# A change to a kernel

A Trainium2 kernel in raw Bass. Each change is traced through the code before it is run; then its result is given, and at the end why.

## The inputs

From the reference program:

~~~python
D_MODEL = 1024
BATCH = 1
SEQ = 256
DEPTH = 2
N_A_LAYERS = DEPTH // 2
N_B_LAYERS = DEPTH - N_A_LAYERS
QB = 128
DA_HEAD_DIM = 64
DA_HEADS = D_MODEL // (2 * DA_HEAD_DIM)
DA_QK = DA_HEADS * 2 * DA_HEAD_DIM
DA_V = DA_HEADS * 2 * DA_HEAD_DIM
DA_IN = 2 * DA_QK + DA_V + DA_V
LAMBDA_INIT = tuple(0.8 - 0.6 * math.exp(-0.3 * l) for l in range(N_A_LAYERS))
SB_HEAD_DIM = 64
SB_HEADS = D_MODEL // SB_HEAD_DIM
SB_W = SB_HEADS * SB_HEAD_DIM
SB_IN = SB_W + SB_W
ROPE_THETA = 500000.0
ROT_DIM = DA_HEAD_DIM // 4
RMS_EPS = 1e-6
N_AB_LAYERS = (DEPTH + 1) // 2
N_C_LAYERS = DEPTH // 2
M_HEADS = 4
M_QK_DIM = 64
M_V_DIM = 128
M_CHUNK = 64
GATE_SOFTCAP = 15.0
G_HEADS = 4
G_K_DIM = 128
G_V_DIM = 128
G_CHUNK = 64
SHORT_CONV = 4
C_HEADS = 8
C_K_DIM = D_MODEL // C_HEADS
C_V_DIM = D_MODEL // C_HEADS
C_CHUNK = 32
D_FF = 2816
FFN_CONV = 3
EPS = 1e-6
M_QK = M_HEADS * M_QK_DIM
M_V = M_HEADS * M_V_DIM
G_QK = G_HEADS * G_K_DIM
G_V = G_HEADS * G_V_DIM
def setup_inputs(seed=0):
    out = dict(first_inputs(seed))
    for name, value in second_inputs(seed + 1).items():
        if name != "x":
            out[name + "_2"] = value
    return out
def setup_inputs(seed=0):
    import zlib
    import numpy as np
    out = dict(_drawn_inputs(seed))
    spreads = {}
    factors = {'a_q_norm': 3.567,
     'a_k_norm': 3.083,
     'a_lk2': 8.0,
     'a_subln': 2.781,
     'kv_norm': 4.094,
     'b_norm': 3.904,
     'norm_gains_2': 3.275,
     'ab_m_norm_2': 8.0,
     'ab_g_a_log_2': 8.0,
     'ab_g_dt_bias_2': 3.098,
     'ab_g_norm_2': 8.0,
     'c_lb_logits_2': 8.0,
     'c_norm_2': 8.0,
     'ffn_conv_b_2': 8.0}
    for name, (base, spread) in spreads.items():
        noise = np.random.default_rng([zlib.crc32(name.encode()), seed]).standard_normal(out[name].shape)
        drawn = base * np.exp(spread * noise) if base else spread * noise
        out[name] = __import__('jax').numpy.asarray(drawn.astype(out[name].dtype))
    for name, factor in factors.items():
        out[name] = (out[name] * factor).astype(out[name].dtype)
    return out
~~~

## The kernel

This version passes the check below. Parts that the changes do not touch are left out, as marked.

~~~python
# ... lines 1 to 3 stand in the diff
from concourse import mybir
F32 = mybir.dt.float32
F32R = mybir.dt.float32r
I32 = mybir.dt.int32
ALU = mybir.AluOpType
ACT = mybir.ActivationFunctionType
AX = mybir.AxisListType
P = 128
D = 1024
S = 256
ST = S // P
KT = D // P
NC = 512
EPS = 1e-6
DA_HEADS, DA_DIM = 8, 64
SB_HEADS, SB_DIM = 16, 64
M_HEADS, G_HEADS, C_HEADS = 4, 4, 8
D_FF = 2816
FT = D_FF // P
LAMBDA_INIT = 0.8 - 0.6 * math.exp(-0.3 * 0)
ROPE_THETA, ROT = 500000.0, 16
LEVELS = [1, 2, 4, 8, 16, 32, 64]
NEG = -1.0e30
PK = 2
PIECE = PK * NC
RAW, SPLIT, AHEAD = 6, 3, 2
SCR = 13312
AB_MQK, AB_MV, AB_MO, AB_MG, AB_GQKV, AB_GG, AB_GAB = 0, 512, 1024, 1536, 1544, 3080, 3592
ROW = {}
def _rows():
# ... lines 34 to 41 left out
    for l in range(2):
        for i, name in enumerate(("tap0", "tap1", "tap2", "bias")):
            ROW[f"{name}_{l}"] = (2 + 2 * l + i // 2) * P + (i % 2) * 2 * FT
_rows()
ROW_COUNTS = [105, 48, 88, 88, 88, 88]
# ... lines 47 to 59 stand in the diff
    def put(name, value):
        at, n = CONST[name]
        t[:, at:at + n] = value
    put("ident", r == c)
    put("upper", r <= c)
    put("after", r > c)
# ... lines 66 to 75 left out
    half = ROT // 2
# ... lines 77 to 92 left out
        self.queue, self.done, self.value = queue, nc.alloc_semaphore(f"{name}_done"), {}
# ... lines 94 to 96 left out
    def mark(self, *step):
        self.count += 1
        if step:
            self.value[step] = self.count
        return 1
    def also(self, *step):
        self.value[step] = self.count
    def wait_ge(self, other, *step):
        value = other.value.get(step, 1)
        if self.met.get(other.done.name, 0) < value:
            self.met[other.done.name] = value
            self.q.wait_ge(other.done, value)
def build(nc, a, out, table):
# ... lines 110 to 113 left out
    sp = Engine(nc, nc.sync, "sp")
# ... lines 115 to 119 left out
    x_res = sb("x_res", ST, D)
    normed = sb("normed", ST, D)
# ... lines 122 to 124 left out
    scr = sb("scr", SCR)
    def over_scr(name, at, *shape):
        return nc.alloc_sbuf_tensor_at(name, [P, *shape], F32R, offset=scr_at + 4 * at)
    u_t = (sb("u_hi", KT, S, dt=F32R), over_scr("u_lo", SCR - 2048, KT, S))
    u2_t = (sb("u2_hi", KT, S, dt=F32R), over_scr("u2_lo", SCR - 4096, KT, S))
# ... lines 130 to 132 left out
    const = sb("const", N_CONST)
# ... lines 134 to 139 left out
    psum = nc.alloc_psum_tensor("psum", [P, 8, NC], F32)
    def c_(name, lo=0, hi=None):
        at, n = CONST[name]
        return const[:, at + lo:at + (n if hi is None else hi)]
# ... lines 144 to 146 left out
    def view(buf, at, *dims):
        n = 1
        for d in dims:
            n *= d
        v = buf[:, at:at + n]
        if len(dims) == 1:
            return v
        names = "abcd"[:len(dims)]
        return v.rearrange(f"p ({' '.join(names)}) -> p {' '.join(names)}",
                           **{m: d for m, d in zip(names[1:], dims[1:])})
# ... lines 157 to 169 left out
    ident = c_("ident")
    in_const, in_rows, in_gain, in_first = (nc.alloc_semaphore(n) for n in ("in_const", "in_rows", "in_gain",
                                                                           "in_first"))
    in_x = [nc.alloc_semaphore(f"in_x{t}") for t in range(ST)]
# ... lines 174 to 186 left out
    def down_piece(l, j):
        return [[(lambda r: r[:, 0:D], a["ffn_w_down_2"][l, j * P:(j + 1) * P, :])]]
# ... lines 189 to 191 left out
            order += up_pieces(l, j) + down_piece(l, j - 1)
        return order + down_piece(l, FT - 1)
# ... lines 194 to 201 stand in the diff
    plan += chunk_pieces(a["ab_w_out_2"][0, :, :], 0, 2) + ffn_pieces(0)
    plan += chunk_pieces(wc, D, 2) + chunk_pieces(wc, 0, 2) + chunk_pieces(wc, 2 * D, 4)
    plan += chunk_pieces(a["c_w_out_2"][0, :, :], 0, 2) + ffn_pieces(1)
# ... lines 205 to 209 left out
    def act_hi():
        i = act.turn
        act.turn += 1
        if i >= len(plan):
            return
        act.q.wait_ge(arrived[i % RAW], landed[i])
        if i >= SPLIT:
            act.wait_ge(pe, "used", i - SPLIT)
        act.q.activation(w_hi[i % SPLIT][:, :], raw[i % RAW][:, :], ACT.Copy).then_inc(act.done, act.mark("hi", i))
    def dve_lo():
        i = dve.turn
        dve.turn += 1
        if i >= len(plan):
            return
        dve.wait_ge(act, "hi", i)
        dve.q.tensor_tensor(w_lo[i % SPLIT][:, :], raw[i % RAW][:, :], w_hi[i % SPLIT][:, :].bitcast(F32),
                            ALU.subtract).then_inc(dve.done, dve.mark("lo", i))
    def pe_take():
        i = pe.turn
        pe.turn += 1
        pe.wait_ge(dve, "lo", i)
        return i, i % SPLIT
    def mm(o, lhs, rhs, start=True, stop=True, loose=False):
        kw = {"skip_group_check": True} if loose else {}
        return pe.q.matmul(o, lhs, rhs, start=start, stop=stop, **kw)
# ... lines 235 to 239 left out
    def tr(o, src, n=P):
        return pe.q.transpose(o, src, ident[0:n, 0:n])
    def pe_quarter(name, c, i, kind, src_t, u, pair, free=()):
        banks = [2 * pair, 2 * pair + 1]
        n, s = pe_take()
        hi, lo = (view(w[s], 0, PK, NC) for w in (w_hi, w_lo))
        pe.wait_ge(dve, u, "lo", i)
        if i == 0:
            for step in free:
                pe.wait_ge(*step)
        for b in range(2):
            for kk in range(PK):
                k = i * PK + kk
                if kind == "tokens":
                    last = mm3(psum[:, banks[b], :], [v[:, k, b * P:(b + 1) * P] for v in src_t],
                               (hi[:, kk, :], lo[:, kk, :]), k == 0, k == KT - 1)
                else:
                    for f in (2 * b, 2 * b + 1):
                        fs = slice(f * P, (f + 1) * P)
                        last = mm3(psum[:, banks[b], (f % 2) * S:(f % 2 + 1) * S], (hi[:, kk, fs], lo[:, kk, fs]),
                                   [v[:, k, :] for v in src_t], k == 0 and f % 2 == 0, k == KT - 1)
            if b == 1:
                last.then_inc(pe.done, pe.mark("used", n))
            elif i == KT // PK - 1:
                last.then_inc(pe.done, pe.mark("half0", name, c))
        if i == KT // PK - 1:
            pe.also("half1", name, c)
# ... lines 267 to 278 stand in the diff
                         scale=scale).then_inc(act.done, act.mark("ev", name, c))
    def dve_feature_half(name, c, dst, pair, scale=1.0):
        dve.wait_ge(pe, "half1", name, c)
        dve.q.tensor_scalar(dst[:, 2:4, :], psum[:, 2 * pair + 1, :].rearrange("p (f t) -> p f t", f=2), scale, None,
                            ALU.mult).then_inc(dve.done, dve.mark("ev", name, c))
    def evicted(name, c):
        return [(act, "ev", name, c), (dve, "ev", name, c)]
    eps1, eps64 = tiny(1), tiny(1)
    def act_rstd(sums, n, dst, *step, eps=eps1):
        act.wait_ge(pool, "eps")
        act.q.activation(dst, sums, ACT.Ln, scale=1.0 / n, bias=eps).then_inc(act.done, act.mark("ln", *step))
        act.wait_ge(act, "ln", *step)
        act.q.activation(dst, dst, ACT.Exp, scale=-0.5).then_inc(act.done, act.mark("rstd", *step))
    norm_sums = {n: [tiny(1) for _ in range(ST)] for n in ("na", "nb", "n00", "n02", "n10", "n12")}
    norm_rstd = {n: [tiny(1) for _ in range(ST)] for n in norm_sums}
    def act_norm(name, dsts, x_ready):
        sums, rstd = norm_sums[name], norm_rstd[name]
        act.q.preload_act_table_set("natural_log_exp_and_others")
        for t in range(ST):
            if x_ready is None:
                act.q.wait_ge(in_x[t], 16)
            else:
                act.wait_ge(dve, *x_ready, t)
            act.q.activation(normed[:, t, :], x_res[:, t, :], ACT.Square, accum_out=sums[t]).then_inc(
                act.done, act.mark("square", name, t))
            act.wait_ge(act, "square", name, t)
            act_rstd(sums[t], D, rstd[t], name, t)
        act.wait_ge(act, "rstd", name, 1)
        for c in range(2):
            cs = slice(c * NC, (c + 1) * NC)
            act.q.activation(normed[:, 1, cs], x_res[:, 1, cs], ACT.Copy, scale=rstd[1]).then_inc(
                act.done, act.mark("normed1", name, c))
        act_features(name, dsts)
    def dve_norm(name, dsts):
        rstd = norm_rstd[name]
        dve.wait_ge(act, "rstd", name, 0)
        for c in range(2):
            cs = slice(c * NC, (c + 1) * NC)
            dve.q.tensor_scalar(normed[:, 0, cs], x_res[:, 0, cs], rstd[0], None, ALU.mult).then_inc(
                dve.done, dve.mark("normed0", name, c))
# ... lines 319 to 324 stand in the diff
            pe.wait_ge(*step)
        for j in range(2):
            for t in range(ST):
# ... lines 328 to 335 stand in the diff
                                        scale=gain(2 * kk + j) if gain else 1.0)
        last.then_inc(act.done, act.mark("hi", name, kk))
    def dve_feature(name, kk, dsts):
        dve.wait_ge(act, "hi", name, kk)
        for (hi, lo), gain in dsts:
            for j in range(2):
                k, x = 2 * kk + j, psum[:, 4 + kk, j * S:(j + 1) * S]
                if gain:
                    last = dve.q.scalar_tensor_tensor(lo[:, k, :], x, gain(k), hi[:, k, :].bitcast(F32), ALU.mult,
                                                      ALU.subtract)
                else:
                    last = dve.q.tensor_tensor(lo[:, k, :], x, hi[:, k, :].bitcast(F32), ALU.subtract)
        last.then_inc(dve.done, dve.mark(name, "lo", kk))
    def pe_features(name, src, ready, free):
        for kk in range(KT // 2):
            pe_feature(name, src, kk, ready(kk) + free(kk))
    def act_features(name, dsts):
        for kk in range(KT // 2):
            act_feature(name, kk, dsts)
    def dve_features(name, dsts):
        for kk in range(KT // 2):
            dve_feature(name, kk, dsts)
    def features_read(name):
        return lambda kk: [(dve, name, "lo", kk)]
    head_sums = {"M": tiny(ST, 4), "G": tiny(ST, 4), "C": tiny(ST, 8)}
    head_rstd = {"M": tiny(ST, 4), "G": tiny(ST, 4), "C": tiny(ST, 8)}
    def act_head_norm(name, o, sq, ready):
        act.q.preload_act_table_set("natural_log_exp_and_others")
        for step in ready:
            act.wait_ge(*step)
        for t in range(ST):
            act.q.activation(sq[:, t], o[:, t], ACT.Square).then_inc(act.done, act.mark("square", name, t))
        act.wait_ge(dve, "sums", name, 1)
        act_rstd(head_sums[name], P, head_rstd[name], name)
    def dve_head_norm(name, dst, o, gates, heads, sq, ready):
        sums, rstd = head_sums[name], head_rstd[name]
        for step in ready:
# ... lines 373 to 377 left out
            dve.q.tensor_reduce(sums[:, t, :], sq[:, t], AX.X, ALU.add).then_inc(dve.done, dve.mark("sums", name, t))
# ... lines 379 to 387 left out
        for _ in range(8):
            act_hi()
    def dve_add(name, c):
        for t in range(ST):
            dst = x_res[:, t, c * NC:(c + 1) * NC]
            dve.wait_ge(pe, f"half{t}", name, c)
            dve.q.tensor_tensor(dst, psum[:, 2 * c + t, :], dst, ALU.add).then_inc(
                dve.done, dve.mark(name, "x", t) if c else dve.mark(name, "x0", t))
# ... lines 396 to 403 left out
        for step in ready:
# ... lines 405 to 409 left out
        for step in ready:
# ... lines 411 to 419 left out
        for step in ready:
# ... lines 421 to 432 left out
    rows = [view(scr, i * P, P) for i in range(6)]
    def as_rows(src):
        return src.rearrange("(r c) -> r c", c=P)
# ... lines 436 to 465 left out
        for i, src in enumerate((a["ab_m_gate_bias_2"][0, 0, :], a["ab_m_gate_bias_2"][0, 1, :],
                                 a["ab_g_dt_bias_2"][0, :], a["ab_g_a_log_2"][0, :])):
            found.append((gate_col[0:4, i:i + 1], src.rearrange("(n a) -> n a", a=1)))
        return found
    row_loads, gain_loads = row_fetches(), gain_fetches()
    rows_in, gains_in = 16 * len(row_loads), 16 * len(gain_loads)
    def gain_of(name):
        return lambda k: col(name, k)
# ... lines 474 to 498 stand in the diff
        pool.q.memset(eps1, EPS)
        pool.q.memset(eps64, DA_DIM * EPS).then_inc(pool.done, pool.mark("eps"))
        for t in range(ST):
            pool.q.wait_ge(in_x[t], 16)
# ... lines 503 to 511 stand in the diff
            for dst, src in piece:
                sp.q.dma_start(dst(raw[i % RAW]), src).then_inc(arrived[i % RAW], 16)
        sp.wait_ge(dve, "f1", "x", 0)
        sp.wait_ge(dve, "f1", "x", 1)
        sp.q.dma_start(out.rearrange("b (t p) n -> p (b t) n", p=P), x_res[:, :, :]).then_inc(out_written, 16)
        sp.q.wait_ge(out_written, 16)
# ... lines 518 to 529 left out
    lam_p, lam_s, lam_e, neg_lam, sub_gain = tiny(2, DA_DIM), tiny(2), tiny(2), tiny(1), tiny(1)
# ... lines 531 to 540 left out
    def a_chunk(c):
        return proj[:, :, A_COLS[c] * NC:(A_COLS[c] + 1) * NC]
# ... lines 543 to 552 left out
    def pe_a_quarter(n):
        c = 3 + n // 4
        pe_quarter("A", c, n % 4, "tokens", u_t, "na", 0, a_evicted(c - 1))
    def act_a_quarter(n):
        act_hi()
# ... lines 558 to 573 stand in the diff
        if c < 2:
            pe.wait_ge(dve, "cols", 5)
        elif c == 2:
            for step in evicted("A", 1):
# ... lines 578 to 583 left out
        last.then_inc(pe.done, pe.mark("A.turned", c))
    def act_a_square(c):
        for step in evicted("A", c):
# ... lines 587 to 589 left out
        act.q.activation(qk_sq[c % 2], a_chunk(c), ACT.Square).then_inc(act.done, act.mark("A.qk_sq", c))
# ... lines 591 to 596 left out
    def act_a_turned(c):
        act.wait_ge(pe, "A.turned", c)
        act.q.activation(a_feat(c)[:, :, 0:P], b4(A_TURN_BANK[c]), ACT.Copy, scale=qk_col[:, c % 2:c % 2 + 1]).then_inc(
            act.done, act.mark("A.qkT", c))
    def dve_a_turned(c):
        dve.wait_ge(pe, "A.turned", c)
# ... lines 603 to 608 left out
    def dve_a_rope(c):
        x = a_groups(c)
        if c % 2:
            dve.wait_ge(act, "rstd", "A.qk", c)
# ... lines 613 to 653 left out
        for step in evicted("A", 4 + h // 4):
# ... lines 655 to 668 left out
    def act_a_probs(h):
# ... lines 670 to 673 left out
        for t in range(ST):
            for c in range(2):
                g = 2 * (h % 4) + c
                last = act.q.activation(probs[z][:, c, tile_cols[t]], sc[:, c, tile_cols[t]], ACT.Exp,
                                        bias=peak[z][:, t, c:c + 1], scale=qk_rstd[:, 2 * (h // 4), t, g:g + 1],
                                        accum_out=denom[z][:, t, c:c + 1])
# ... lines 680 to 706 left out
    def dve_a_out(h):
        dve.wait_ge(pe, "A.value", h)
        dve.q.tensor_tensor(ao_tok[:, :, h * P:(h + 1) * P], bo[:, 0:S].rearrange("p (t n) -> p t n", t=ST),
                            inv[:, h, :, 0].unsqueeze(2).broadcast_to([P, ST, P]), ALU.mult).then_inc(
            dve.done, dve.mark("A.out", h))
    def pair_cols(e):
        return slice(e * S, (e + 1) * S)
    def act_a_pair_square(e):
        act.wait_ge(dve, "A.out", 2 * e + 1)
        if e >= 2:
            act.wait_ge(dve, "A.ao_sum", e - 2)
        act.q.activation(head_sq[e % 2], ao_tok[:, :, pair_cols(e)], ACT.Square).then_inc(
            act.done, act.mark("A.ao_sq", e))
    def act_a_pair_rstd(e):
        act.wait_ge(dve, "A.ao_sum", e)
        act_rstd(ao_sum[:, e], P, ao_rstd[:, e], "A.ao", e)
    def dve_a_pair_sum(e):
        dve.wait_ge(act, "A.ao_sq", e)
        dve.q.tensor_reduce(ao_sum[:, e], head_sq[e % 2].rearrange("p t (h n) -> p t h n", n=P), AX.X,
                            ALU.add).then_inc(dve.done, dve.mark("A.ao_sum", e))
    def dve_a_pair_gate(e):
        for step in a_evicted(6 + e // 2):
            dve.wait_ge(*step)
        dve.wait_ge(dve, "A.out", 2 * e + 1)
        dve.q.tensor_tensor(normed[:, :, pair_cols(e)], ao_tok[:, :, pair_cols(e)], a_gate[:, :, pair_cols(e)],
                            ALU.mult).then_inc(dve.done, dve.mark("A.gated", e))
    def dve_a_pair_norm(e):
        dve.wait_ge(act, "rstd", "A.ao", e)
        dve.wait_ge(dve, "A.gated", e)
        y = normed[:, :, pair_cols(e)].rearrange("p t (h n) -> p t h n", n=P)
        dve.q.tensor_tensor(y, y, ao_rstd[:, e].unsqueeze(3).broadcast_to([P, ST, 2, P]), ALU.mult).then_inc(
            dve.done, dve.mark("A.heads", e))
# ... lines 739 to 745 stand in the diff
        pe_quarter("Ao", c, i, "tokens", u2_t, "ya", c, free)
# ... lines 747 to 753 stand in the diff
            if i >= 4:
                pe.wait_ge(dve, "cols", i - 4)
            tr(psum[:, 4 + i % 4, 0:n], rows[i][0:n, :], n).then_inc(pe.done, pe.mark("cols", i))
        for i in range(4):
            pe_quarter("A", 2, i, "tokens", u_t, "na", 0, A_BEFORE[2])
# ... lines 759 to 762 left out
        for step in range(DA_HEADS + 2):
# ... lines 764 to 779 left out
        pe_a_out(0)
# ... lines 781 to 806 stand in the diff
        act_a_rstd(1)
        act.wait_ge(dve, "A.lam_s")
        act.q.activation(lam_e, lam_s, ACT.Exp).then_inc(act.done, act.mark("A.lam_e"))
        act_hi()
# ... lines 811 to 817 stand in the diff
            if step == 2:
# ... lines 819 to 830 left out
            if step < DA_HEADS:
# ... lines 832 to 856 stand in the diff
            dve.done, dve.mark("A.neg_lam"))
        dve.wait_ge(dve, "A.neg_lam")
# ... lines 859 to 865 stand in the diff
        for i, (name, half) in enumerate((("cos", 0), ("sin", 1), ("sin", 0), ("cos", 1))):
            last = dve.q.tensor_tensor(
                turns[:, :, i], c_(name).rearrange("p (t d) -> p t d", t=ST).unsqueeze(1).broadcast_to([P, 2, ST, 8]),
                qk_gain[:, :, 8 * half:8 * half + 8].unsqueeze(2).broadcast_to([P, 2, ST, 8]), ALU.mult)
# ... lines 870 to 873 left out
        dve.q.tensor_reduce(lam_s, lam_p, AX.X, ALU.add).then_inc(dve.done, dve.mark("A.lam_s"))
# ... lines 875 to 881 stand in the diff
        dve_lo()
# ... lines 883 to 889 stand in the diff
            dve.q.tensor_copy(cols[:, i * P + skip:i * P + n], psum[:, 4 + i % 4, skip:n]).then_inc(
                dve.done, dve.mark("cols", i))
        dve_lo()
        dve_a_sum(1)
        dve_lo()
        dve_a_rope(1)
        dve_lo()
        dve_a_lambda()
        dve.wait_ge(dve, "cols", 0)
        dve.q.tensor_scalar(sub_gain, col("subln"), 1.0 - LAMBDA_INIT, None, ALU.mult).then_inc(
# ... lines 900 to 906 stand in the diff
            if step == 2:
# ... lines 908 to 914 left out
            if step >= 4:
                dve_a_out(step - 4)
            dve_a_quarter(2 * step + 1)
            if step in (0, 2):
# ... lines 919 to 950 stand in the diff
    work = [view(scr, 1536 + i * 768, 2, 384) for i in range(2)]
    stick = [view(scr, 3072 + i * 768, 2, 384) for i in range(2)]
    sb_z = [psum[:, 4 + 2 * i:6 + 2 * i, 0:384] for i in range(2)]
    HP = SB_HEADS // 2
    def pair_bcast(name):
        return c_(name).unsqueeze(1).broadcast_to([P, 2, 384])
    def b_features(c):
        return (kt if c < 2 else qt)[:, 4 * (c % 2):4 * (c % 2) + 4, :]
    def b_tokens(c):
        return (bv_tok if c < 6 else b_gate)[:, :, (c % 2) * NC:(c % 2 + 1) * NC]
# ... lines 961 to 977 stand in the diff
    lg = cols[:, ROW["lb"]:ROW["lb"] + 16].rearrange("p (l k) -> p l k", l=2)
# ... lines 979 to 981 left out
    def dve_lower_bounds():
# ... lines 983 to 985 left out
        dve.q.tensor_tensor(lbe, lg, lbm.unsqueeze(1).broadcast_to([P, 2, 8]), ALU.subtract).then_inc(
# ... lines 987 to 992 left out
        dve.q.tensor_tensor(lbe, lbe, lbs.unsqueeze(1).broadcast_to([P, 2, 8]), ALU.mult).then_inc(
# ... lines 994 to 1001 left out
        dve.q.tensor_scalar(q_scale, lb, -1.0, 1.0, ALU.mult, ALU.add).then_inc(dve.done, dve.mark("C.lb7"))
# ... lines 1003 to 1013 stand in the diff
            if 0 <= hp < HP:
                i, bank = hp % 2, 2 + hp % 2
                pe.wait_ge(act, "B.stick", hp)
                for s in evicted("B", 4) + evicted("B", 5):
# ... lines 1018 to 1046 left out
                pe_b_quarter(n)
        pe_features("yb", normed, lambda kk: [(dve, "B.gated", 0), (dve, "B.gated", 1)],
# ... lines 1049 to 1060 stand in the diff
            hp = step - 2
            if 0 <= hp < HP:
# ... lines 1063 to 1065 left out
            if 0 <= hp < HP:
# ... lines 1067 to 1072 left out
                act.q.activation(work[i], work[i], ACT.Exp, scale=-1.0).then_inc(act.done, act.mark("B.exp", hp))
# ... lines 1074 to 1077 left out
        for step in evicted("B", 6) + evicted("B", 7):
            act.wait_ge(*step)
        act.q.activation(b_gate, b_gate, ACT.Silu).then_inc(act.done, act.mark("B.gate"))
# ... lines 1081 to 1091 stand in the diff
            hp = step - 3
            if 0 <= hp < HP:
# ... lines 1094 to 1101 left out
                dve.q.scalar_tensor_tensor(stick[hp % 2], sb_z[hp % 2], 0.0, pair_bcast("sb_bias"), ALU.min,
                                           ALU.add).then_inc(dve.done, dve.mark("B.log", hp))
            hp = step - 1
            if 0 <= hp < HP:
# ... lines 1106 to 1112 left out
                dve.q.tensor_tensor(soft[i], soft[i], pair_bcast("sb_mask"), ALU.mult).then_inc(
# ... lines 1114 to 1118 left out
        for t in range(ST):
            dve.q.tensor_tensor(normed[:, t, :], bo_tok[:, t, :], b_gate[:, t, :], ALU.mult).then_inc(
# ... lines 1121 to 1171 left out
        for kk in range(4):
# ... lines 1173 to 1283 left out
    def act_conv(n):
        tiles, taps, stride, base, pair = conv_of(n)
        act.wait_ge(pe, "AB.gates")
        for f in range(4):
            act.wait_ge(pe, f"half{f // 2}", "AB", n)
            act.q.activation(cv[:, tiles + f, :], psum[:, 2 * pair + f // 2, (f % 2) * S:(f % 2 + 1) * S], ACT.Copy,
                             scale=col(taps, 3 * stride + base + f)).then_inc(act.done, act.mark("tap3", n, f))
# ... lines 1291 to 1293 left out
    def dve_conv(n):
        tiles, taps, stride, base, pair = conv_of(n)
        for tap in (2, 1, 0):
            back = 3 - tap
            for f in range(4):
# ... lines 1299 to 1302 left out
                dst, src = cv[:, tiles + f, :], psum[:, 2 * pair + f // 2, (f % 2) * S:(f % 2 + 1) * S]
# ... lines 1304 to 1307 left out
    def pe_ab_quarter(n):
        c = 3 + n // 4
        free = {3: [(dve, "conv", 2)], 4: [(dve, "conv", 3)]}.get(c) or evicted("AB", c - 1)
# ... lines 1311 to 1326 left out
            dve.q.tensor_copy(v1[:, 1, :, 0:P], b4(1)).then_inc(dve.done, dve.mark("ev", "AB", 4))
        elif n % 4 == 3:
            dve_token_half("AB", 3 + n // 4, o_gate if n == 11 else g_gate, 0)
    def pe_ab():
        pe_norm("n00", features_read("yb"))
        pe_gates()
        for n in range(3):
            free = [(dve, "conv", 0)] if n == 2 else [(dve, "Bo", "x", 0), (dve, "Bo", "x", 1)]
# ... lines 1335 to 1401 left out
        for step in evicted("AB", 6):
# ... lines 1403 to 1478 left out
        for step in evicted("AB", 5):
            act.wait_ge(*step)
        act.q.activation(o_gate, o_gate, ACT.Sigmoid).then_inc(act.done, act.mark("AB.o_gate"))
        for step in evicted("AB", 6):
# ... lines 1483 to 1485 left out
        act.q.activation(dm, dm, ACT.Exp, scale=-1.0).then_inc(act.done, act.mark("AB.dm"))
# ... lines 1487 to 1520 left out
        dve.q.tensor_tensor(gu, c_("upper").unsqueeze(1).unsqueeze(1).broadcast_to([P, 4, ST, P]),
                            gcol[:, R_G, :, :].rearrange("p t h -> p h t").unsqueeze(3).broadcast_to([P, 4, ST, P]),
                            ALU.mult).then_inc(dve.done, dve.mark("AB.gu"))
        dve_ab_quarter(1)
        dve.wait_ge(act, "AB.dg")
        dve.q.tensor_tensor(dg, dg, c_("upper").unsqueeze(1).broadcast_to([P, 8, P]), ALU.mult).then_inc(
            dve.done, dve.mark("AB.dg"))
# ... lines 1528 to 1567 left out
        dve.q.tensor_tensor(diag, diag, c_("upper").unsqueeze(1).unsqueeze(1).broadcast_to([P, 4, 2, P]),
                            ALU.mult).then_inc(dve.done, dve.mark("AB.dm_causal"))
# ... lines 1570 to 1652 left out
    def pe_up(l, j):
        for part in range(2):
            n, s = pe_take()
            hi, lo = (view(w[s], 0, 2, KT // 2, P) for w in (w_hi, w_lo))
# ... lines 1657 to 1669 left out
    def act_up(l, j):
# ... lines 1671 to 1675 left out
        for i in range(2):
            last = act.q.activation(conv[j % 2][:, i, :], psum[:, j % 2, i * S:(i + 1) * S], ACT.Identity,
                                    scale=col(f"tap2_{l}", j + i * FT), bias=col(f"bias_{l}", j + i * FT))
# ... lines 1679 to 1785 left out
        before = ("C.kept", i - 3, g) if m >= 6 else ("C.diag", (m - 2) // 2) if m >= 2 else ("n10", "lo", 3)
# ... lines 1787 to 1797 left out
        for step in c_evicted(1) + c_evicted(3):
# ... lines 1799 to 1805 left out
        b, before = c_bank(i, g)
# ... lines 1807 to 1818 left out
        b, before = c_bank(len(LEVELS), g)
# ... lines 1820 to 1832 left out
        dst = c_pair(qd, n, g, 1)
# ... lines 1834 to 1841 left out
        dst = c_pair(kd_f, n, g, 0)
# ... lines 1843 to 1850 left out
        dst = group_att(g).rearrange("p j (b two n) -> p (j b) two n", two=2, n=n)[:, :, 1, :].rearrange(
            "p (j b) n -> p j b n", j=8)
        mask = level_mask(i).rearrange("p (b two n) -> p b two n", two=2, n=n)[:, :, 1, :]
        src = psum[:, c_bank(i, g)[0], :].rearrange("p (j b n) -> p j b n", j=8, n=n)
# ... lines 1855 to 1860 left out
        src = psum[:, c_bank(i, g)[0], :].rearrange("p (j b n) -> p j b n", j=8, n=n)
# ... lines 1862 to 1875 left out
        for step, (i, g) in enumerate(C_STEPS):
# ... lines 1877 to 1885 left out
        for step in c_evicted(4) + c_evicted(5):
# ... lines 1887 to 1916 left out
        for _ in range(4):
# ... lines 1918 to 1927 left out
        for _ in range(4):
# ... lines 1929 to 1931 left out
        for step, (i, g) in enumerate(C_STEPS):
# ... lines 1933 to 1976 left out
        for _ in range(4):
# ... lines 1978 to 1988 left out
        for _ in range(3):
# ... lines 1990 to 1995 left out
        for step, (i, g) in enumerate(C_STEPS):
# ... lines 1997 to 2058 left out
    for engine in (pe, act, dve, pool, sp):
# ... lines 2060 to 2077 left out
    table = nc.dram_tensor("in_table", tab.shape, F32, kind="ExternalInput").ap()
# ... lines 2079 to 2082 left out
~~~

## The check

Each version is built for the chip and then run in the instruction-level simulator with its race detector on. The run must end, and the outputs must be finite and agree with the reference within bounds. A version can fail by a data race, a semaphore race, a deadlock, NaN or inf, wrong values, a read of memory that it has not written, or a refusal by the build. The simulator fills memory that was never written with NaN and refuses most reads of bytes that still belong to an earlier tile. The race detector takes semaphore waits and drains, with what follows from them, as order. Queue order serves between TensorE's matmuls and transposes, except in the row-tile case below; on another engine it does not order a compute instruction's write after an earlier compute instruction's read, whatever the distance. It also counts as data races, when nothing orders them, two engines on one PSUM bank and 32-partition quadrant, reads included; two matmuls from different row tiles of one tiling mode into one bank and quadrant; and two Pool instructions in which different Q7 cores both read or both write the same 16 partitions, the cores being counted from each operand's start partition. A wait on an engine's compute instruction covers its earlier compute instructions. Most reads of SBUF or PSUM bytes last written under another tensor's name are refused, padding included.

## Change 1, to the kernel above

~~~diff
--- before.py
+++ after.py
@@ -1,3 +1,4 @@
+import itertools
 import math
 import numpy as np
 import concourse.bass as bass
@@ -47,13 +48,14 @@
 CONST = {}
 def _const():
     at = 0
-    for name, n in [("ident", P), ("upper", P), ("after", P), ("sb_neg", P), ("neg_ones", P), ("ones", P),
-                    ("causal_neg", P), ("sb_mask", 3 * P), ("sb_bias", 3 * P), ("levels", P * len(LEVELS)),
-                    ("cos", ST * ROT // 2), ("sin", ST * ROT // 2), ("select", 4 * P)]:
+    for name, n in [("ident", P), ("causal_neg", P), ("cos", ST * ROT // 2), ("sin", ST * ROT // 2), ("upper", P),
+                    ("after", P), ("sb_neg", P), ("neg_ones", P), ("ones", P), ("sb_mask", 3 * P), ("sb_bias", 3 * P),
+                    ("levels", P * len(LEVELS)), ("select", 4 * P)]:
         CONST[name] = (at, n)
         at += n
     return at
 N_CONST = _const()
+FIRST_CONST = CONST["upper"][0]
 def constant_table():
     t = np.zeros((P, N_CONST), np.float32)
     r, c = np.arange(P)[:, None], np.arange(P)[None, :]
@@ -194,8 +196,9 @@
     wa, wkv, wb = a["a_w_in"][0, :, :], a["w_kv"], a["b_w_in"][0, :, :]
     wab, wc = a["ab_w_in_2"][0, :, :], a["c_w_in_2"][0, :, :]
     plan = sum((chunk_pieces(wa, c * NC, 1) for c in (0, 2, 1, 3, 4, 5, 6, 7)), [])
+    A_OUT = [(0, 0), (0, 1), (1, 0), (1, 1), (0, 2), (0, 3), (1, 2), (1, 3)]
     a_out = [chunk_pieces(a["a_w_out"][0, :, :], c * NC, 1) for c in range(2)]
-    plan += [a_out[c][i] for c, i in ((0, 0), (0, 1), (1, 0), (1, 1), (0, 2), (1, 2), (0, 3), (1, 3))]
+    plan += [a_out[c][i] for c, i in A_OUT]
     plan += chunk_pieces(wkv, 0, 2) + chunk_pieces(wb, 0, 2) + chunk_pieces(wkv, D, 2) + chunk_pieces(wb, D, 2)
     plan += chunk_pieces(a["b_w_out"][0, :, :], 0, 2)
     plan += chunk_pieces(wab, AB_GQKV, 3) + chunk_pieces(wab, AB_MQK, 3) + chunk_pieces(wab, AB_GG, 1)
@@ -267,12 +270,22 @@
     def pe_chunk(name, c, kind, src_t, u, pair, free=()):
         for i in range(4):
             pe_quarter(name, c, i, kind, src_t, u, pair, free)
-    def act_token_half(name, c, dst, pair):
+    def act_token_half(name, c, dst, pair, norm=None):
         act.wait_ge(pe, "half0", name, c)
-        act.q.activation(dst[:, 0], psum[:, 2 * pair, :], ACT.Copy).then_inc(act.done, act.mark("ev", name, c))
-    def dve_token_half(name, c, dst, pair):
+        scale = 1.0
+        if norm:
+            act.wait_ge(act, "rstd", norm, 0)
+            scale = norm_rstd[norm][0]
+        act.q.activation(dst[:, 0], psum[:, 2 * pair, :], ACT.Copy, scale=scale).then_inc(
+            act.done, act.mark("ev", name, c))
+    def dve_token_half(name, c, dst, pair, norm=None):
         dve.wait_ge(pe, "half1", name, c)
-        dve.q.tensor_copy(dst[:, 1], psum[:, 2 * pair + 1, :]).then_inc(dve.done, dve.mark("ev", name, c))
+        if norm:
+            dve.wait_ge(act, "rstd", norm, 1)
+            dve.q.tensor_scalar(dst[:, 1], psum[:, 2 * pair + 1, :], norm_rstd[norm][1], None, ALU.mult).then_inc(
+                dve.done, dve.mark("ev", name, c))
+        else:
+            dve.q.tensor_copy(dst[:, 1], psum[:, 2 * pair + 1, :]).then_inc(dve.done, dve.mark("ev", name, c))
     def act_feature_half(name, c, dst, pair, scale=1.0):
         act.wait_ge(pe, "half0", name, c)
         act.q.activation(dst[:, 0:2, :], psum[:, 2 * pair, :].rearrange("p (f t) -> p f t", f=2), ACT.Copy,
@@ -319,6 +332,40 @@
         dve_features(name, dsts)
     def pe_norm(name, free):
         pe_features(name, normed, lambda kk: [(dve, "normed0", name, kk // 2), (act, "normed1", name, kk // 2)], free)
+    def act_rms(name, x_ready):
+        sums, rstd = norm_sums[name], norm_rstd[name]
+        for t in range(ST):
+            if x_ready:
+                act.wait_ge(dve, x_ready, "x0", t)
+                act.wait_ge(dve, x_ready, "x", t)
+            act.q.activation(normed[:, t, :], x_res[:, t, :], ACT.Square, accum_out=sums[t]).then_inc(
+                act.done, act.mark("square", name, t))
+            act.wait_ge(act, "square", name, t)
+            act_rstd(sums[t], D, rstd[t], name, t)
+    rms_diag, rms_row = view(scr, 7936, ST, P), view(scr, 7680, S)
+    def dve_rms_diag(name):
+        for t in range(ST):
+            dve.wait_ge(act, "rstd", name, t)
+            last = dve.q.tensor_scalar(rms_diag[:, t, :], ident, norm_rstd[name][t], None, ALU.mult)
+        last.then_inc(dve.done, dve.mark("rms_diag", name))
+    def pe_rms_row(name, bank, *free):
+        pe.wait_ge(dve, "rms_diag", name)
+        for step in free:
+            pe.wait_ge(*step)
+        for t in range(ST):
+            last = mm(psum[:, bank, t * P:(t + 1) * P], c_("ones"), rms_diag[:, t, :])
+        last.then_inc(pe.done, pe.mark("rms_row", name))
+    def dve_rms_row(name, bank):
+        dve.wait_ge(pe, "rms_row", name)
+        dve.q.tensor_copy(rms_row, psum[:, bank, 0:S]).then_inc(dve.done, dve.mark("rms_row", name))
+    def dve_feature_rms(name, c, dst, pair, scale, norm):
+        dve.wait_ge(dve, "rms_row", norm)
+        for b in range(2):
+            dve.wait_ge(pe, f"half{b}", name, c)
+            last = dve.q.scalar_tensor_tensor(dst[:, 2 * b:2 * b + 2, :],
+                                              psum[:, 2 * pair + b, :].rearrange("p (f t) -> p f t", f=2), scale,
+                                              rms_row.unsqueeze(1).broadcast_to([P, 2, S]), ALU.mult, ALU.mult)
+        last.then_inc(dve.done, dve.mark("ev", name, c))
     def pe_feature(name, src, kk, ready):
         b = 4 + kk
         for step in ready:
@@ -328,8 +375,8 @@
                 last = tr(psum[:, b, (j * ST + t) * P:(j * ST + t + 1) * P],
                           src[:, t, (2 * kk + j) * P:(2 * kk + j + 1) * P])
         last.then_inc(pe.done, pe.mark("turned", name, kk))
-    def act_feature(name, kk, dsts):
-        act.wait_ge(pe, "turned", name, kk)
+    def act_feature(name, kk, dsts, turned=None):
+        act.wait_ge(pe, "turned", turned or name, kk)
         for (hi, lo), gain in dsts:
             for j in range(2):
                 last = act.q.activation(hi[:, 2 * kk + j, :], psum[:, 4 + kk, j * S:(j + 1) * S], ACT.Copy,
@@ -474,25 +521,33 @@
     def pe_start():
         pe.q.wait_ge(in_first, 32)
         tr(psum[:, 0, 0:8], rows[0][0:8, :], 8).then_inc(pe.done, pe.mark("cols0"))
-        pe_norm("na", lambda kk: [])
+        for t in range(ST):
+            pe.q.wait_ge(in_x[t], 16)
+        for kk in range(4):
+            pe_feature("na", x_res, kk, [])
+    NA = [(u_t, gain_of("a_norm"))]
     def act_start():
-        for t in range(ST):
-            act.q.dma_start(x_res[:, t, :], a["x"][0, t * P:(t + 1) * P, :]).then_inc(in_x[t], 16)
-        act.q.dma_start(const[:, 0:P], table[:, 0:P]).then_inc(in_first, 16)
-        act.q.dma_start(rows[0][0:8, :], as_rows(a["a_norm"][0, :])).then_inc(in_first, 16)
-        act_norm("na", [(u_t, gain_of("a_norm"))], None)
+        act.q.dma_start(x_res[:, 0, :], a["x"][0, 0:P, :]).then_inc(in_x[0], 16)
+        act.q.dma_start(const[:, 0:FIRST_CONST], table[:, 0:FIRST_CONST]).then_inc(in_first, 16)
+        act.q.preload_act_table_set("natural_log_exp_and_others")
+        act.wait_ge(dve, "cols0")
+        act_feature("na", 0, NA)
+        act_feature("na", 1, NA)
         act_hi()
+        act_feature("na", 2, NA)
+        act_feature("na", 3, NA)
         act_hi()
-        act.q.dma_start(const[:, P:], table[:, P:]).then_inc(in_const, 16)
-        for dst, src in row_loads:
-            act.q.dma_start(dst, src).then_inc(in_rows, 16)
-        for dst, src in gain_loads:
-            act.q.dma_start(dst, src).then_inc(in_gain, 16)
+        for t in range(ST):
+            act.q.wait_ge(in_x[t], 16)
+        act_rms("na", None)
     def dve_start():
         dve.wait_ge(pe, "cols0")
         dve.q.tensor_copy(cols[:, 0:8], psum[:, 0, 0:8]).then_inc(dve.done, dve.mark("cols0"))
-        dve_norm("na", [(u_t, gain_of("a_norm"))])
-        dve_lo()
+        dve_feature("na", 0, NA)
+        dve_feature("na", 1, NA)
+        dve_lo()
+        dve_feature("na", 2, NA)
+        dve_feature("na", 3, NA)
         dve_lo()
     def pool_start():
         w3 = wab.rearrange("(k p) n -> p k n", p=P)
@@ -503,9 +558,21 @@
         pool.q.dma_start(gate_w[:, :, 0:8], w3[:, :, AB_MG:AB_MG + 8]).then_inc(in_gate_w, 16)
         pool.q.dma_start(gate_w[:, :, 8:16], w3[:, :, AB_GAB:AB_GAB + 8]).then_inc(in_gate_w, 16)
     def sp_program():
-        for t in range(ST):
-            sp.q.wait_ge(in_x[t], 16)
+        sp.q.dma_start(x_res[:, 1, :], a["x"][0, P:2 * P, :]).then_inc(in_x[1], 16)
+        sp.q.dma_start(rows[0][0:8, :], as_rows(a["a_norm"][0, :])).then_inc(in_first, 16)
+        rest = iter(row_loads)
         for i, piece in enumerate(plan):
+            if i == 1:
+                for t in range(ST):
+                    sp.q.wait_ge(in_x[t], 16)
+            elif i == 4:
+                for dst, src in gain_loads:
+                    sp.q.dma_start(dst, src).then_inc(in_gain, 16)
+            elif 6 <= i < 11:
+                for dst, src in itertools.islice(rest, 8):
+                    sp.q.dma_start(dst, src).then_inc(in_rows, 16)
+            elif i == 12:
+                sp.q.dma_start(const[:, FIRST_CONST:], table[:, FIRST_CONST:]).then_inc(in_const, 16)
             if i >= RAW:
                 sp.wait_ge(act, "hi", i - RAW)
                 sp.wait_ge(dve, "lo", i - RAW)
@@ -558,16 +625,17 @@
         if n % 4 == 3:
             c = 3 + n // 4
             if c < 6:
-                act_token_half("A", c, a_chunk(c), 0)
+                act_token_half("A", c, a_chunk(c), 0, "na")
             else:
                 for b in range(2):
                     act.wait_ge(pe, f"half{b}", "A", c)
-                    last = act.q.activation(a_chunk(c)[:, b], psum[:, b, :], ACT.Silu)
+                    last = act.q.activation(a_chunk(c)[:, b], psum[:, b, :], ACT.Silu, scale=norm_rstd["na"][b])
                 last.then_inc(act.done, act.mark("ev", "A", c))
+                act.q.preload_act_table_set("natural_log_exp_and_others")
     def dve_a_quarter(n):
         dve_lo()
         if n % 4 == 3 and n < 12:
-            dve_token_half("A", 3 + n // 4, a_chunk(3 + n // 4), 0)
+            dve_token_half("A", 3 + n // 4, a_chunk(3 + n // 4), 0, "na")
     def pe_a_turn(c):
         b = A_TURN_BANK[c]
         pe.wait_ge(dve, "A.rope", c)
@@ -739,7 +807,6 @@
     def pe_a_features(kk):
         pe.wait_ge(act, "A.probs", 6 + kk // 2)
         pe_feature("ya", normed, kk, [(dve, "A.heads", kk)])
-    A_OUT = [(0, 0), (0, 1), (1, 0), (1, 1), (0, 2), (1, 2), (0, 3), (1, 3)]
     def pe_a_out(n):
         c, i = A_OUT[n]
         free = a_evicted(7) if c == 0 else [(act, "A.mixT", DA_HEADS - 1), (dve, "A.out", DA_HEADS - 1)]
@@ -747,7 +814,6 @@
     def pe_a():
         for c in range(2):
             pe_chunk("A", c, "tokens", u_t, "na", a_pair(c), A_BEFORE[c])
-        pe.q.wait_ge(in_const, 16)
         pe.q.wait_ge(in_rows, rows_in)
         for i, n in enumerate(ROW_COUNTS):
             pe.wait_ge(dve, "na", "lo", i % 4)
@@ -781,26 +847,33 @@
         pe_a_values(7)
         pe_a_out(1)
         pe_a_out(2)
+        pe_a_out(3)
         pe_a_features(2)
+        pe_a_out(4)
         pe_a_features(3)
-        for n in range(3, 8):
+        for n in range(5, 7):
             pe_a_out(n)
+        for kk in range(2):
+            pe_nb_feature(kk)
+        pe_a_out(7)
+        for kk in range(2, 4):
+            pe_nb_feature(kk)
     def act_a():
         for _ in range(4):
             act_hi()
-        act_token_half("A", 0, a_chunk(0), 0)
+        act_token_half("A", 0, a_chunk(0), 0, "na")
         act_hi()
         act_a_square(0)
         act_hi()
         act_a_rstd(0)
-        act.q.wait_ge(in_const, 16)
+        act.q.wait_ge(in_first, 32)
         act.q.activation(ident_r[:, :], ident, ACT.Copy)
         act.q.activation(causal_r[:, 0:P], c_("causal_neg"), ACT.Copy)
         act.q.activation(causal_r[:, P:2 * P], ident, ACT.Copy, scale=0.0)
         act.q.activation(causal_r[:, 2 * P:], c_("causal_neg"), ACT.Copy).then_inc(act.done, act.mark("A.causal"))
         act_hi()
         act_hi()
-        act_token_half("A", 1, a_chunk(1), 1)
+        act_token_half("A", 1, a_chunk(1), 1, "na")
         act_hi()
         act_a_square(1)
         act_hi()
@@ -811,7 +884,7 @@
         act.wait_ge(dve, "A.qk_col")
         act_a_turned(0)
         act_hi()
-        act_token_half("A", 2, a_chunk(2), 0)
+        act_token_half("A", 2, a_chunk(2), 0, "na")
         act_a_quarter(0)
         act_a_turned(1)
         for step in range(DA_HEADS + 2):
@@ -832,25 +905,31 @@
                 act_a_probs(step)
             if step == 3:
                 act_a_turned(3)
-            if step >= 8:
-                act_a_pair_square(step - 8)
-                act_a_pair_rstd(step - 8)
             if step < 9:
                 act_a_quarter(2 * step + 2)
-        act_feature("ya", 0, [(u2_t, lambda k: sub_gain)])
+            if step in (6, 8):
+                act_a_pair_square(step // 2 - 3)
+            elif step in (7, 9):
+                act_a_pair_rstd(step // 2 - 3)
+        ya = [(u2_t, lambda k: sub_gain)]
+        act_feature("ya", 0, ya)
         act_a_pair_square(2)
         act_hi()
+        act_feature("ya", 1, ya)
         act_a_pair_rstd(2)
-        act_feature("ya", 1, [(u2_t, lambda k: sub_gain)])
         act_hi()
         act_a_pair_square(3)
+        act_hi()
         act_a_pair_rstd(3)
         act_hi()
+        act_feature("ya", 2, ya)
         act_hi()
-        act_feature("ya", 2, [(u2_t, lambda k: sub_gain)])
-        act_feature("ya", 3, [(u2_t, lambda k: sub_gain)])
-        for _ in range(4):
+        act_feature("ya", 3, ya)
+        for _ in range(3):
             act_hi()
+        for kk in range(4):
+            act_feature("nb", kk, NB)
+        act_rms("nb", "Ao")
     def dve_a_lambda():
         dve.wait_ge(act, "A.lam_e")
         dve.q.tensor_tensor(neg_lam, lam_e[:, 1:2], lam_e[:, 0:1], ALU.subtract).then_inc(
@@ -859,7 +938,7 @@
         dve.q.tensor_scalar(neg_lam, neg_lam, LAMBDA_INIT, None, ALU.subtract).then_inc(dve.done, dve.mark("A.lam"))
     def dve_a_parameters():
         dve.q.wait_ge(in_gain, gains_in)
-        dve.q.wait_ge(in_const, 16)
+        dve.q.wait_ge(in_first, 32)
         for at in (0, 64):
             last = dve.q.memset(qk_col[at:at + ROT, :], 1.0)
         last.then_inc(dve.done, dve.mark("A.qk_col"))
@@ -875,7 +954,7 @@
     def dve_a():
         for _ in range(4):
             dve_lo()
-        dve_token_half("A", 0, a_chunk(0), 0)
+        dve_token_half("A", 0, a_chunk(0), 0, "na")
         dve_lo()
         dve_a_parameters()
         dve_a_sum(0)
@@ -883,7 +962,7 @@
         dve_a_rope(0)
         dve_lo()
         dve_lo()
-        dve_token_half("A", 1, a_chunk(1), 1)
+        dve_token_half("A", 1, a_chunk(1), 1, "na")
         for i, n in enumerate(ROW_COUNTS):
             skip = 8 if i == 0 else 0
             dve.wait_ge(pe, "cols", i)
@@ -900,7 +979,7 @@
             dve.done, dve.mark("A.sub_gain"))
         dve_a_turned(0)
         dve_lo()
-        dve_token_half("A", 2, a_chunk(2), 0)
+        dve_token_half("A", 2, a_chunk(2), 0, "na")
         dve_a_quarter(0)
         dve_a_turned(1)
         for step in range(DA_HEADS + 2):
@@ -919,32 +998,48 @@
                 dve_a_rope(2 + step // 2)
             if step == 3:
                 dve_a_turned(3)
-            if step >= 8:
-                dve_a_pair_gate(step - 8)
-                dve_a_pair_sum(step - 8)
-                dve_a_pair_norm(step - 8)
+            if step == 7:
+                dve_a_pair_sum(0)
+            elif step == 8:
+                dve_a_pair_gate(0)
+                dve_a_pair_norm(0)
+                dve_a_pair_gate(1)
+                dve_a_pair_sum(1)
+            elif step == 9:
+                dve_a_pair_norm(1)
             if step < 9:
                 dve_a_quarter(2 * step + 2)
-        dve_feature("ya", 0, [(u2_t, lambda k: sub_gain)])
+        ya = [(u2_t, lambda k: sub_gain)]
+        dve_feature("ya", 0, ya)
+        dve_a_out(6)
         dve_a_pair_gate(2)
+        dve_feature("ya", 1, ya)
         dve_a_pair_sum(2)
-        dve_a_out(6)
-        dve_feature("ya", 1, [(u2_t, lambda k: sub_gain)])
-        dve_lo()
+        dve_lo()
+        dve_a_out(7)
         dve_a_pair_norm(2)
-        dve_a_out(7)
+        dve_lo()
         dve_a_pair_gate(3)
         dve_a_pair_sum(3)
         dve_lo()
         dve_a_pair_norm(3)
-        dve_lo()
-        dve_lo()
-        dve_feature("ya", 2, [(u2_t, lambda k: sub_gain)])
-        dve_feature("ya", 3, [(u2_t, lambda k: sub_gain)])
-        for _ in range(4):
-            dve_lo()
-        for c in range(2):
-            dve_add("Ao", c)
+        dve_feature("ya", 2, ya)
+        dve_lo()
+        dve_lo()
+        dve_feature("ya", 3, ya)
+        dve_lo()
+        dve_add("Ao", 0)
+        dve_lo()
+        dve_feature("nb", 0, NB)
+        dve_feature("nb", 1, NB)
+        dve_lo()
+        dve_add("Ao", 1)
+        dve_feature("nb", 2, NB)
+        dve_feature("nb", 3, NB)
+    NB, NB2 = [(u_t, gain_of("kv_norm"))], [(u2_t, gain_of("b_norm"))]
+    def pe_nb_feature(kk):
+        pe_feature("nb", x_res, kk, [(dve, "ya", "lo", kk)]
+                   + [(dve, "Ao", "x" if kk // 2 else "x0", t) for t in range(ST)])
     bv_tok, b_gate = view(big, 0, ST, D), view(big, ST * D, ST, D)
     bo_tok = view(big, 2 * ST * D, ST, D)
     soft = [view(scr, i * 768, 2, 384) for i in range(2)]
@@ -961,17 +1056,22 @@
     def pe_b_quarter(n):
         if n < 16:
             c = 4 + n // 4
-            pe_quarter("B", c, n % 4, "tokens", u_t if c < 6 else u2_t, "nb", 0, evicted("B", 2 if c == 4 else c - 1))
+            pe_quarter("B", c, n % 4, "tokens", u_t if c < 6 else u2_t, "nb" if c < 6 else "nb2", 0,
+                       b_evicted(2 if c == 4 else c - 1))
     def act_b_quarter(n):
         if n < 16:
             act_hi()
             if n % 4 == 3:
-                act_token_half("B", 4 + n // 4, b_tokens(4 + n // 4), 0)
+                act_token_half("B", 4 + n // 4, b_tokens(4 + n // 4), 0, "nb")
     def dve_b_quarter(n):
         if n < 16:
             dve_lo()
             if n % 4 == 3:
-                dve_token_half("B", 4 + n // 4, b_tokens(4 + n // 4), 0)
+                dve_token_half("B", 4 + n // 4, b_tokens(4 + n // 4), 0, "nb")
+    def b_evicted(c):
+        return [(dve, "ev", "B", c)] if c < 4 else evicted("B", c)
+    def b_scale(c):
+        return 1.0 if c < 2 else SB_DIM ** -0.5
     def b_quarters(step):
         return range(4 * step, 4 * step + 4) if step < 2 else range(6 + step, 7 + step)
     lbm, lbe, lbs, lb, q_scale = tiny(8), tiny(2, 8), tiny(8), tiny(8), tiny(8)
@@ -1003,11 +1103,15 @@
         dve.wait_ge(dve, "C.lb7")
         dve.q.tensor_scalar(q_scale, q_scale, P ** -0.5, None, ALU.mult).then_inc(dve.done, dve.mark("C.lb"))
     def pe_b():
-        pe_norm("nb", features_read("ya"))
+        pe.q.wait_ge(in_const, 16)
         for c in range(4):
-            before = [(dve, "Ao", "x", 0), (dve, "Ao", "x", 1)] if c < 2 else evicted("B", c - 2)
-            pe_chunk("B", c, "features", u_t if c < 2 else u2_t, "nb", c % 2, before)
-        for step in evicted("B", 1) + evicted("B", 3) + [(dve, "nb", "lo", 3)]:
+            before = {0: [(dve, "Ao", "x0", 0), (dve, "Ao", "x0", 1)],
+                      1: [(dve, "Ao", "x", 1), (dve, "rms_row", "nb")]}.get(c) or b_evicted(c - 2)
+            for i in range(4):
+                pe_quarter("B", c, i, "features", u_t if c < 2 else u2_t, "nb" if c < 2 else "nb2", c % 2, before)
+                if (c, i) == (0, 1):
+                    pe_rms_row("nb", 2, (dve, "Ao", "x", 0))
+        for step in b_evicted(1) + b_evicted(3) + [(dve, "nb2", "lo", 3)]:
             pe.wait_ge(*step)
         for step in range(HP + 3):
             hp = step - 3
@@ -1049,12 +1153,12 @@
                     lambda kk: [(dve, "B.out", HP - 1)])
         pe_add_projection("Bo", "yb", lambda c: [*evicted("B", 7), (dve, "B.out", HP - 1)])
     def act_b():
-        act_norm("nb", [(u_t, gain_of("kv_norm")), (u2_t, gain_of("b_norm"))], ("Ao", "x"))
-        act.q.preload_act_table_set("natural_log_exp_and_others")
         for c in range(4):
-            for _ in range(4):
+            for i in range(4):
                 act_hi()
-            act_feature_half("B", c, b_features(c), c % 2, 1.0 if c < 2 else SB_DIM ** -0.5)
+                if c == 0:
+                    act.wait_ge(pe, "half1", "Ao", 1)
+                    act_feature("nb2", i, NB2, "nb")
             if c == 0:
                 act_lower_bounds()
         for step in range(HP + 3):
@@ -1081,11 +1185,17 @@
         act_features("yb", [(y_t, None)])
         act_add_projection("Bo")
     def dve_b():
-        dve_norm("nb", [(u_t, gain_of("kv_norm")), (u2_t, gain_of("b_norm"))])
+        dve.q.wait_ge(in_const, 16)
         for c in range(4):
-            for _ in range(4):
+            for i in range(4):
                 dve_lo()
-            dve_feature_half("B", c, b_features(c), c % 2, 1.0 if c < 2 else SB_DIM ** -0.5)
+                if c == 0:
+                    if i == 0:
+                        dve_rms_diag("nb")
+                    if i == 2:
+                        dve_rms_row("nb", 2)
+                    dve_feature("nb2", i, NB2)
+            dve_feature_rms("B", c, b_features(c), c % 2, b_scale(c), "nb")
             if c == 0:
                 dve_lower_bounds()
         for step in range(HP + 3):
~~~

### Trace

1. Hunks in order.
- `CONST` is reordered; `FIRST_CONST` = 128+128+16+16 = 288 columns.
- `A_OUT` moves up, and (0,3) now precedes (1,2) in both `plan` and `pe_a_out`.
- The token-half evictions gain an rstd scale.
- New `act_rms`, `rms_diag` (scr 7936..8192), `rms_row` (scr 7680..7936), `pe_rms_row` on bank 2, `dve_feature_rms`.
- `act_feature` gains `turned`.
- The start transposes raw `x_res` into banks 4..7; DMAs move to SP.
- A evictions are scaled; the `in_const` waits become `in_first` or move to B.
- The A tail is reordered on PE, ACT and DVE; "nb" features move into it.
- B: "nb2" reads banks 4..7 a second time into `u2_t`; chunks 0..3 are evicted by DVE alone.

2. Start semaphores. `in_first` gets one DMA from ACT and one from SP, total 32, and every wait is for 32. Each `in_x[t]` has one DMA. `ident`, `causal_neg`, `cos` and `sin` lie below column 288. `act.wait_ge(dve, "cols0")` precedes the gain reads. SP issues at most 5×8 = 40 row loads; the length of `row_loads` is left out, as are other constant uses in A.

3. Piece numbering. A holds pieces 0..31, `Ao` 32..39, and B chunk 0 holds 40..43. ACT calls `act_hi` 2 times in the start, 12 before quarter 0 and 20 in the quarters, which makes 34. The tail has 1+1+1+1+1+3 = 8 calls, hi 34..41, as many as before. DVE's tail also has 8, lo 34..41. `act_b` therefore begins at hi 42, and hi i waits on `"used", i - 3`.

4. Pair steps in the loop. ACT runs square(0) at step 6, rstd(0) at 7, square(1) at 8 and rstd(9//2−3 = 1) at 9. They need `A.out` 1 (DVE step 5), sum 0 (step 7), `A.out` 3 (step 7) and sum 1 (step 8). Gates 0 and 1 need chunk 6, evicted at quarter 15, step 7. Every producer named is at an earlier step, except sum 0, at rstd(0)'s own step 7; it needs square(0) of step 6, so these waits form no cycle.

5. Can the tail hang? PE order: out1, out2, out3, features 2, out4, features 3, out5, out6, nb0, nb1, out7, nb2, nb3.
- out3 needs lo 35, which follows `dve_a_pair_norm(2)`. rstd(2) needs sum 2, which follows "ya" 1 on DVE; ACT issues "ya" 1 before rstd(2).
- out4 = (0,2) needs lo 36 and "ya" lo 2. ACT's "ya" 2 follows hi 37, which needs only out2.
- out5 = (0,3) needs lo 37 and "ya" lo 3; hi 38 needs out3.
- ACT's "nb" 0 follows hi 41, which needs out6; out6 needs lo 38, issued before "ya" 3.
- `dve_add("Ao", 1)` needs out7, which needs lo 39 and, through PE's nb0, `x0`; both are earlier on DVE.

The chain completes on the printed lines.

6. "nb" transposes. kk 0 and 1 read `x_res` columns 0..511 after `("Ao","x0",t)`; kk 2 and 3 read 512..1023 after `("Ao","x",t)`. Bank 4+kk is overwritten after `(dve,"ya","lo",kk)`, which itself waited on ACT's read. `act_rms("nb")` writes `normed` after ACT waited on "turned" "nb" 3, which comes after PE's last "ya" read. `u2_t` is rewritten behind `act.wait_ge(pe, "half1", "Ao", 1)`. These lines close all four accesses.

7. Second read of banks 4..7. `act_feature("nb2", i, NB2, "nb")` reads `psum[:, 4 + i]` and waits only on `"turned","nb",i`. `dve_feature("nb", kk)` reads the same bank on all 128 partitions. In the old code ACT read both destinations before one "hi" mark, and DVE read afterwards. Does ACT now come after DVE's `("nb","lo",i)`? DVE's order is: lo 40, nb0, nb1, lo 41, add(Ao,1) marking `x` 0 and 1, nb2, nb3, lo 42.
- i = 0 and 1 (banks 4 and 5): `act_rms` waited on `("Ao","x",1)`, which follows nb0 and nb1. Ordered.
- i = 3 (bank 7): hi 45 waits on used 42; PE took piece 42 after lo 42, which follows nb3. Ordered.
- i = 2 (bank 6): hi 44 waits on used 41, which is B quarter (0,1). Before that mark PE waited on lo 40, lo 41, `("nb","lo",0)`, `("nb","lo",1)` and the `Ao` marks. All of these precede DVE's nb2.

8. Other routes for i = 2.
- `half1 Ao 1` is out7, which is earlier still.
- `arrived` for piece 44 comes from SP after hi 38 and lo 38.
- ACT's latest direct wait on DVE is `("Ao","x",1)`.
- `pe_rms_row` waits on `rms_diag`, which does follow nb3, but it is issued after used 41 and ACT has not waited past that mark.
- In the other direction, DVE's nb2 waits only on `("hi","nb",2)`, an ACT instruction before the "nb2" read.

So ACT's read of bank 6 for "nb2" and DVE's read of bank 6 in `dve_feature("nb", 2, NB)` have no order either way. The Trainium skill, page "PSUM — Partial Sum Buffer", states that two engines on one bank and quadrant collide even when both only read, and the check counts this as a data race.

9. Bank 2 and the rms row. `pe_rms_row` writes columns 0..255 after `("Ao","x",0)`, DVE's read of bank 2. Each matmul starts and stops its own group, so nothing accumulates. Chunk 1 (banks 2 and 3) waits on `rms_row` and `("Ao","x",1)`. `dve_feature_rms` takes one PSUM tensor input and one SBUF broadcast, which is legal. `c_("ones")` is read behind `pe.q.wait_ge(in_const, 16)`. The A buffers' offsets in scr are left out.

10. Can B hang? DVE's "nb2" i follows hi 42+i. `dve_rms_row` at i = 2 needs PE's row matmul, which needs `rms_diag` from i = 0. Quarter (0,2) needs lo 42 and nb lo 2, both already issued. Chunk 2 waits on "nb2" marks made during c = 0, so each wait has an earlier producer.

11. Values. The rstd is per token, so it commutes with the projection: it is a partition scale in the token layout and `rms_row` in the feature layout. The Silu's `scale` applies before the function. `kv_norm` and `b_norm` share one rstd of the same `x_res`.

12. Weighing. The printed lines show no hang, no refused operand and no wrong value. The one fault traced is the pair of reads of bank 6 by ACT and DVE, which lacks an order on every schedule because no chain of waits links them. The forecast is a data race, a PSUM bank conflict early in B chunk 0.

Verdict before the run: it fails with a data race (chance of passing: 10 in 100).

### Result

The version failed with a data race.

~~~text
PsumBankConflict: PSUM bank conflict (core 0): Activation READ(psum) and the earlier DVE READ(psum) both use PSUM bank 6, partitions 0-31, and nothing orders them: the earlier instruction is DVE instruction #202 and engine Activation is only synchronized with DVE instructions through #200.
Prior Instruction I-8564 : DVE TensorScalarPtr out=[dt.float32r@u_lo_49_set+1280:[[2048, 128], [1, 256]]] in=[dt.float32@psum_set+3328:[[4096, 128], [1, 256]], dt.float32@cols_set+13:[[768, 128], [1, 1]], dt.float32@u_hi_set+1280:[[2048, 128], [1, 256]]] op0=AluOpType.mult reverse0=False op1=AluOpType.subtract reverse1=False apply_transpose=False is_tensor_scalar_addr=False is_scalar_tensor_tensor=True is_tensor_tensor_scan=False negate_second_output=False  update:S[dve_done]++1
Current Instruction I-6778 : ACT Activation out=[dt.float32r@u2_hi_set+1024:[[2048, 128], [1, 256]]] in=[dt.float32@psum_set+3072:[[4096, 128], [1, 256]], 0, dt.float32@cols_set+20:[[768, 128], [1, 1]], 0] func=ActivationFunctionType.Copy 
~~~

## Trying a fix

Steps 7 and 8 found it. The message's bank 6 is `psum[:, 4 + 2]`: DVE #202 is a read in `dve_feature("nb", 2, NB)`, the Activation read is `act_feature("nb2", 2, NB2, "nb")`, and ACT's waits reach DVE only through #200. ACT needs the mark `("nb", "lo", i)`.

~~~diff
--- before.py
+++ after.py
@@ -1159,4 +1159,5 @@
                 if c == 0:
                     act.wait_ge(pe, "half1", "Ao", 1)
+                    act.wait_ge(dve, "nb", "lo", i)
                     act_feature("nb2", i, NB2, "nb")
             if c == 0:
~~~

The wait puts each second ACT read of banks 4 to 7 after DVE's last "nb" read of that bank, so bank 6 is ordered. It cannot hang: DVE issues nb2 and nb3 in `dve_a`, and they need only earlier ACT marks, PE's "turned" marks and `("Ao", "x", t)`. No buffer or count changes. The remaining risk is a fault in left-out lines that the first one hid, such as the owners of scr 7680 to 8192. Chance of passing: 82 in 100.

The patched version passed the check.

The run confirms that `act.wait_ge(dve, "nb", "lo", i)` removes the race and that B does not hang; the patched version was not run on a chip. It cures the fault and gives up only the overlap of the two reads of bank 6; at i = 0, 1 and 3 the order was already there. The forecast's "need only" is too narrow: PE's transposes also wait on `("ya", "lo", kk)`.

## Why change 1 failed

The check counts two engines on one PSUM bank and quadrant as a race when nothing orders them, reads included, even on different columns. Before the change ACT wrote both destinations before one `"hi"` mark, on which DVE waited. A chip would be harmed if the reads overlap: the Trainium skill, page "PSUM — Partial Sum Buffer", states that such readers raise `PSUM_COLLISION` and mostly get wrong data.

The trace in hindsight. Step 7 decided it by testing each i on its own, and step 8 closed the other routes; both hold. Steps 2 and 9 rested on left-out lines (the length of `row_loads`, other constant uses in A, the scr offsets of A buffers), and step 3's 20 calls in the quarters included calls in left-out lines. The patched version differs only by the added wait, so these doubts are settled for the check. The trace named no second fault, and the run showed none.

To carry over. When a change adds a second, later read of a PSUM bank by one engine, check for each loop index that a chain of waits orders it against the other engine's reads of that bank in the same quadrant, one way or the other. A wait by both readers on the TensorE write that they read does not by itself order the two readers.
